# A change to a kernel

A Trainium2 kernel in raw Bass. Each change is traced through the code before it is run; then its result is given, and at the end why.

## The inputs

From the reference program:

~~~python
D_MODEL = 1024
BATCH = 1
SEQ = 512
DEPTH = 2
CHUNK = 64
MEM_LEN = 256
N_A_LAYERS = DEPTH // 2
N_B_LAYERS = DEPTH - N_A_LAYERS
MEM_HEADS = 4
MEM_HEAD_DIM = 64
MEM_W = MEM_HEADS * MEM_HEAD_DIM
MAIN_W = D_MODEL - MEM_W
CONV_W = MAIN_W
CONV_K = 3
DIFF_HEAD_DIM = 64
DIFF_HEADS = MAIN_W // (2 * DIFF_HEAD_DIM)
DIFF_QK = DIFF_HEADS * DIFF_HEAD_DIM
ROPE_DIM = DIFF_HEAD_DIM // 4
ROPE_THETA = 500000.0
D_FF = 4 * D_MODEL
Q_BLOCK = 128
EPS = 1e-6
SUBLN_EPS = 1e-5
DEPTH_2 = 1
D_MIX = D_MODEL
CONV_CH = D_MIX // 2
CONV_GROUPS = 8
CONV_WIDTH = 31
SB_HEADS = 8
SB_HEAD_DIM = 64
SB_WIDTH = SB_HEADS * SB_HEAD_DIM
D_FF_2 = int(math.ceil((8 * D_MODEL / 3) / 256) * 256)
IN_COLS = 2 * CONV_CH + 3 * SB_WIDTH
_drawn_inputs = setup_inputs
def setup_inputs(seed=0):
    out = dict(first_inputs(seed))
    for name, value in second_inputs(seed + 1).items():
        if name != "x":
            out[name + "_2"] = value
    return out
def setup_inputs(seed=0):
    import zlib
    import numpy as np
    out = dict(_drawn_inputs(seed))
    spreads = {}
    factors = {'norm_mlp': 3.811,
     'b_q_norm': 8.0,
     'b_subln': 45.368,
     'kv_norm': 5.144,
     'k_norm': 8.0,
     'mem_norm': 8.0,
     'mem_q_norm': 8.0,
     'mem_k_norm': 8.0,
     'conv_b_2': 22.424,
     'conv_ln_g_2': 117.511,
     'conv_ln_b_2': 200.0,
     'g_pre_mix_2': 8.0,
     'attn_norm_g_2': 64.0,
     'g_post_mix_2': 31.494,
     'g_pre_ffn_2': 24.734,
     'g_post_ffn_2': 34.996}
    for name, (base, spread) in spreads.items():
        noise = np.random.default_rng([zlib.crc32(name.encode()), seed]).standard_normal(out[name].shape)
        drawn = base * np.exp(spread * noise) if base else spread * noise
        out[name] = __import__('jax').numpy.asarray(drawn.astype(out[name].dtype))
    for name, factor in factors.items():
        out[name] = (out[name] * factor).astype(out[name].dtype)
    return out
~~~

## The kernel

This version passes the check below. Parts that the changes do not touch are left out, as marked.

~~~python
import itertools
import math
import numpy as np
import concourse.bass as bass
from concourse import mybir
ALU = mybir.AluOpType
ACT = mybir.ActivationFunctionType
AX = mybir.AxisListType
F32 = mybir.dt.float32
F32R = mybir.dt.float32r
BF16 = mybir.dt.bfloat16
T = 512
# ... lines 13 to 22 left out
    parts, at = [], 0
# ... lines 24 to 64 left out
    def wait_ge(self, sem, value):
        if value > self.met.get(sem.name, 0):
            self.e.wait_ge(sem, value)
            self.met[sem.name] = value
class Chunk:
    def __init__(self, first, ks, n, tiles, at):
        self.first, self.ks, self.n, self.tiles, self.at = first, ks, n, tiles, at
        self.kts = [len(k) for k in ks]
        self.last = first + len(ks) - 1
def build(nc, cols, ins, out):
    sems = {}
    def S(name):
        if name not in sems:
            sems[name] = nc.alloc_semaphore(f"s_{name}")
        return sems[name]
# ... lines 80 to 92 left out
    banks = [nc.alloc_psum_tensor(f"ps{b}", [128, 512], F32) for b in range(8)]
# ... lines 94 to 100 left out
    CON = sb([128, 2 * 128 + 64])
# ... lines 102 to 113 left out
    ONES = CON[:, 128:256]
# ... lines 115 to 117 left out
        at = [r_off if off is None else off]
# ... lines 119 to 123 left out
        take.at = at
# ... lines 125 to 130 left out
    SL, CH = {}, {}
    n_at = [0]
    def slab(parts, r0, kt, gain=None):
        src, at = [], 0
# ... lines 135 to 139 left out
    def chunk(parts, ks, tiles=4, gain=None):
# ... lines 141 to 143 left out
        c = Chunk(first, ks, sum(p[2] for p in parts), tiles, n_at[0])
        n_at[0] += tiles - 1
# ... lines 146 to 149 left out
    for l in range(2):
        CH["mem", l] = chunk([(W["w_mem_kv"][l], 0, 512)], by(2), tiles=2)
    CH["qm"] = chunk([(W["a_w_in"][0], 2304, 256)], by(4))
    for j in range(6):
        for c, c0 in enumerate((768, 1536, 0)):
            SL["gate", 3 * j + c] = slab([(W["a_w_in"][0], c0 + j * 128, 128)], 0, 8)
    for l in range(2):
# ... lines 157 to 159 left out
        else:
# ... lines 161 to 165 left out
            CH["va"] = chunk([(wkv, 768, 512)], by(2), gain="kv")
            CH["o1", 0] = chunk([(wo, 0, 512)], [[6, 7], [4, 5]])
            CH["o1", 1] = chunk([(wo, 512, 512)], [[6, 7], [4, 5], [0, 1]])
            CH["o2", 0] = chunk([(wo, 0, 512)], [[0, 1], [2, 3]])
            CH["o2", 1] = chunk([(wo, 512, 512)], [[2, 3]])
        for g in range(4):
            for m in range(8):
                SL["up", l, 8 * g + m] = slab([(W["w_up"][l], (8 * g + m) * 128, 128)], 0, 8)
# ... lines 174 to 181 stand in the diff
    for x in IN_FIRST:
        in_tile(x)
# ... lines 184 to 190 stand in the diff
    FG = (8, 8, 6)
    F0 = (0, 8, 16)
    for g, f in enumerate(FG):
        for m in range(F0[g], F0[g] + f):
            SL["gt", m] = slab([(W["w_gate_2"][0], m * 128, 128)], 0, 8)
            SL["u2", m] = slab([(W["w_up_2"][0], m * 128, 128)], 0, 8)
        w = W["w_down_2"][0][F0[g] * 128:(F0[g] + f) * 128, :]
        if g < 2:
            CH["down2", g, 0] = chunk([(w, 0, 512)], by(2, f))
        DN = [(1, j) for j in range(f // 2)] if g < 2 else [(0, 0), (0, 1), (1, 0), (1, 1), (0, 2), (1, 2)]
        for n, j in DN:
            SL["down2", g, n, j] = slab([(w, 512 * n, 512)], 256 * j, 2)
# ... lines 203 to 205 left out
    def tile_of(c, t):
        return (S("w_used"), c.last + 1) if t == c.tiles - 1 else (S("n_tile"), c.at + t + 1)
# ... lines 208 to 226 left out
    def attention_steps(slots, u0, every, after=0):
# ... lines 228 to 250 left out
    PIECES = [(c, j, t) for c in ("qb", "kb", "qa", "ka", "va", ("o1", 0), ("o1", 1), ("o2", 0))
# ... lines 252 to 257 left out
    for c, buf, at in (("qb", "QB", 13), ("kb", "KB", 29), ("qa", "QA", 45), ("ka", "KA", 61)):
# ... lines 259 to 262 left out
    for t in range(4):
# ... lines 264 to 268 left out
        PLAN_B[77 + t].append(("ev", "va", t))
# ... lines 270 to 298 left out
    for t in range(4):
        PLAN_B[85 + t].append(("add", ("o1", 0), t))
        PLAN_B[97 + t].append(("add", ("o1", 1), t))
    CV_GROUPS = [range(0, 10), range(10, 20), range(20, 31)]
    TAPS = [(j, k) for j in range(3) for k in range(31)]
    PLAN_C = []
    for n, x in enumerate(IN_FIRST):
        PLAN_C += [("tile", x), ("w", SL["in", x] + 3), ("ev", x)]
        if n < 2:
            PLAN_C += [("lo", x)]
        else:
            PLAN_C += [("taps", 2), ("lo", x), ("taps", 1 if x[0] in "qk" else 2)]
    for j in range(4):
# ... lines 312 to 319 stand in the diff
            PLAN_C += [("ev", b[1])]
# ... lines 321 to 330 stand in the diff
            PLAN_C += [("va", u - 2)]
        PLAN_C += [("sp", u)]
        if u >= 1:
            PLAN_C += [("ex", u - 1)]
# ... lines 335 to 342 stand in the diff
            PLAN_C += [("kp", u - 2)]
        PLAN_C += [BEHIND[u]]
        if u < 5:
# ... lines 346 to 358 stand in the diff
    QK = [x for x in EV if x[0] != "g"]
    GATES = [x for x in EV if x[0] == "g"]
    PAIR_NORMS = [("pair", s[1]) if s[0] == "ps" else ("ln",) for s in PLAN_C if s[0] in ("ps", "ln_var")]
    assert PAIR_NORMS == [("pair", s[1]) if s[0] == "pr" else ("ln",) for s in PLAN_C if s[0] in ("pr", "ln_rs")]
    IN_7 = [s for s in PLAN_C if s[0] in ("cv", "pt", "ln_sub", "ln_var", "ln_mul") or s[0] == "tile" and s[1] in IN_LATER]
    class Mem:
        pass
    def numbered(m, plan, heads0):
# ... lines 367 to 393 left out
    A.quad, A.after = {}, {}
    for i, a in enumerate(A.head):
        A.quad[a] = i % 2
        A.after[a] = USE[("A",) + list(A.head)[i - 2]] + 1 if i >= 2 else 0
# ... lines 398 to 476 left out
    GL = take([128, 4, T + 30])
    GLH, GLL = take([128, T + 30], F32R), take([128, T + 30], F32R)
    CV = take([128, 4, T])
    T4 = take([128, 2, T])
# ... lines 481 to 506 left out
    def in_done(x):
        return (S("glu"), GLU.index(int(x[1])) + 1) if x[0] == "v" else (S("in_ev"), EV.index(x) + 1)
    def out_of_7(step):
        kind = step[0]
        if kind == "tile":
            return in_done(step[1])
        if kind == "cv":
            return S("cv_ev"), step[1] + 1
        if kind == "pt":
            return S("pair_n"), step[1] + 1
        if kind == "ln_var":
            return S("rs_v"), USE["ln",] + 1
        return S("ln_dve"), 4 if kind == "ln_sub" else 8
    def strip_done(name, n, t):
        if t == 3:
            return S("w_used"), (SL["out", n, 3] if name == "out" else SL["down2", 2, n, 2]) + 1
# ... lines 523 to 539 left out
    def gpsimd_program(e):
# ... lines 541 to 565 left out
        def rope(buf, t):
# ... lines 567 to 584 left out
            TTT(x2, x2, tr[:, :, 0:8], ALU.add).then_inc(S("roped"), 1)
# ... lines 586 to 601 left out
    def tensor_program(e):
        q = Lane(e)
        mm = e.matmul
        at = {"slab": 0}
        def next_slab():
            i = at["slab"]
            at["slab"] += 1
            q.wait_ge(S("w_lo"), 2 * i + 2)
            return i, WH[i % N_SPLIT], WL[i % N_SPLIT]
        def mm3(ps, lh, ll, rh, rl, start, stop, skip=False):
            k = dict(skip_group_check=True) if skip else {}
            mm(ps, lh, rh, start=start, stop=False, **k)
            mm(ps, lh, rl, start=False, stop=False, **k)
            return mm(ps, ll, rh, start=False, stop=stop, **k)
        def no_step(*a):
            pass
        def tile_t(xh, xl, job, bank, free, turn=no_step, step=no_step):
            i, wh, wl = next_slab()
# ... lines 620 to 628 left out
            m.then_inc(S("w_used"), 1)
            step(1)
        def tile_n(c, xh, xl, ready, b0, free, turn=no_step, step=no_step, behind=no_step, done=0):
            n, order = c.n, [k for ks in c.ks for k in ks]
            for j, ks in enumerate(c.ks):
                if j < done:
                    continue
                i, wh, wl = next_slab()
                for t in range(c.tiles):
# ... lines 638 to 645 left out
                    if t == c.tiles - 1:
                        m.then_inc(S("w_used"), 1)
# ... lines 648 to 660 left out
        def turn_first(src, job, tiles=4):
# ... lines 662 to 664 left out
        def turn_next(src, job, k, tiles=4):
# ... lines 666 to 674 left out
        def mem_step(m, kind, *a):
# ... lines 676 to 680 left out
            if kind == "kt":
                l, pr = a
# ... lines 683 to 686 left out
            elif kind == "qt":
# ... lines 688 to 691 left out
                for pr in range(2):
                    i = e.transpose(turns[:, 128 * pr:128 * pr + 128], m.q(a[0])[:, 128 * pr:128 * pr + 128], IDENT)
                i.then_inc(S(p + "b6"), 1)
            elif kind == "s":
                u, i, pr = a[0], a[0] // 2, a[0] % 2
                q.wait_ge(S(p + "b6_lo"), m.hi["qt", i] + 1)
                if m.l == 0:
                    q.wait_ge(S(p + "b6_lo"), m.hi["kt", 0, pr] + 1)
                else:
                    q.wait_ge(S("ma_b6_lo"), A.hi["kt", 1, pr] + 1)
                q.wait_ge(S(p + "exp"), 2 * u)
                for hh in range(2):
                    r = slice(64 * hh, 64 * hh + 64)
                    mm3(banks[m.lb + hh][:, 0:256], m.QMh[r, pr, 128 * i:128 * i + 128],
                        m.QMl[r, pr, 128 * i:128 * i + 128], KMh[m.l][r, pr, :], KMl[m.l][r, pr, :], True, True).then_inc(
# ... lines 707 to 713 left out
            elif kind == "v":
                u, pr = a[0], a[0] % 2
# ... lines 716 to 720 left out
                for hh in range(2):
                    c = slice(128 * pr + 64 * hh, 128 * pr + 64 * hh + 64)
# ... lines 723 to 727 left out
            elif kind == "o":
                i_ = a[0]
                q.wait_ge(S(p + "out"), 2 * i_ + 2)
                for pr in range(2):
                    i = e.transpose(turns[:, 128 * pr:128 * pr + 128], m.OM[:, i_ % 2, 128 * pr:128 * pr + 128], IDENT)
# ... lines 733 to 808 left out
        held = []
        def piece(c, j, t, ks):
            chunk = CH[c]
            if t == 0 and ks[0] == chunk.ks[j][0]:
                held[:] = next_slab()
            _, wh, wl = held
# ... lines 815 to 832 left out
            if k == chunk.ks[j][-1]:
                if t == 3:
                    m.then_inc(S("w_used"), 1)
                elif k == chunk.ks[-1][-1]:
                    m.then_inc(S("n_tile"), 1)
        def piece_free(c, t):
# ... lines 839 to 844 left out
            elif c == "va":
# ... lines 846 to 852 left out
        def head_sums(g):
            q.wait_ge(S("sub_sq"), g + 1)
            for t in range(4):
                m = mm(banks[B.lb][:, 256 + 2 * t:258 + 2 * t], OQ1[:, 128 * t:128 * t + 128], ONES[:, 0:2], start=True,
                       stop=True)
            return m
        def unit_step(kind, *a):
# ... lines 860 to 871 left out
            elif kind == "D":
# ... lines 873 to 885 left out
                for w in range(2):
# ... lines 887 to 891 left out
                    m = mm(banks[b][:, c0 + nk - 128:c0 + nk], IDB[:, :], CHB[:, :], start=False, stop=True)
# ... lines 893 to 899 left out
            elif kind == "V":
# ... lines 901 to 905 left out
                ph, pl = PTs[w]
                for kb in range(2 * w + 2):
                    vh, vl = values_of(g, kb)
                    m = mm3(banks[B.pb][:, 256 * w:256 * w + 256], vh, vl, ph[:, kb, :], pl[:, kb, :], kb == 0,
# ... lines 910 to 942 left out
        def in_free(n):
            if n < 4:
                q.wait_ge(S("res"), RES["mlp", 1] + 28 + n + 1)
            else:
                q.wait_ge(*in_done(IN_FIRST[n - 4]))
        def v2_slab(j):
            c = CH["v2"]
            _, wh, wl = next_slab()
            for t in range(4):
# ... lines 952 to 957 left out
                if t == 3:
                    m.then_inc(S("w_used"), 1)
# ... lines 960 to 962 left out
            i = IN_7.index(step)
            if i:
                q.wait_ge(*out_of_7(IN_7[i - 1]))
            else:
                q.wait_ge(S("vz_lo"), 4)
        def logits(u):
            z, p = u % 2, u // 2 % 3
            r = slice(64 * z, 64 * z + 64)
# ... lines 971 to 977 stand in the diff
                mm3(zap(z, c), KZh[r, p, 128 * c:128 * c + 128], KZl[r, p, 128 * c:128 * c + 128],
                    QZh[r, p, QS0[c]:T], QZl[r, p, QS0[c]:T], c != 3, False, skip=True)
                m = 256 if c == 3 else 128
                i = mm(zap(z, c)[:, 0:m], IDB[:, :], STB[:, 256 - m:256], start=False, stop=False,
                       skip_group_check=True)
                if c != 2:
                    i.then_inc(S("sb_s"), 1)
        def between(u):
            z = u % 2
            for half, part in enumerate((SPh, SPl)):
# ... lines 988 to 991 left out
                for b in (3, 2, 1, 0):
                    for c in range(b, 4):
                        lhs = NTRI if c == b else NONE_
                        i = mm(zap(z, b)[:, QS0[c] - QS0[b]:], lhs[:, :], part[:, OFF[c]:OFF[c] + T - QS0[c]],
                               start=False, stop=(c == 3 and half == 1), skip_group_check=True)
            i.then_inc(S("between"), 1)
        def values(u):
# ... lines 999 to 1001 left out
            q.wait_ge(S("keep"), u)
# ... lines 1003 to 1008 left out
        def conv_group(g):
            taps = CV_GROUPS[g]
            q.wait_ge(S("cv_g"), 1)
            for k in taps:
                q.wait_ge(S("diag"), 8 if g == 2 else 6 if k >= 16 else 2 * g + 2)
                x = slice(k, k + T)
                m = mm3(banks[7][:, :], DH[:, k % 16, :], DL[:, k % 16, :], GLH[:, x], GLL[:, x], k == taps[0],
                        k == taps[-1])
            m.then_inc(S("cv_used"), 1)
        def block_step(kind, *a):
# ... lines 1019 to 1021 left out
            if kind == "tile":
                n = IN_FIRST.index(a[0]) if a[0] in IN_FIRST else -1
# ... lines 1024 to 1028 left out
            elif kind == "v2":
# ... lines 1030 to 1032 left out
            elif kind == "bt":
                between(a[0])
            elif kind == "va":
                values(a[0])
            elif kind == "cv":
# ... lines 1038 to 1040 left out
            elif kind == "ps":
                q.wait_ge(S("pair_sq"), a[0] + 1)
                q.wait_ge(S("keep"), 2 * a[0] + 2)
                for t in range(4):
                    m = mm(banks[6][:, 2 * t:2 * t + 2], OQ[:, 128 * t:128 * t + 128], HALF[:, :], start=True, stop=True)
                m.then_inc(S("pair_ps"), 1)
            elif kind == "pt":
                q.wait_ge(S("pair_b"), a[0] + 1)
# ... lines 1049 to 1068 stand in the diff
                for t in range(4):
                    m = e.transpose(banks[7][:, 128 * t:128 * t + 128], LNR[:, t:t + 1].broadcast_to([128, 128]), IDENT)
                m.then_inc(S("ln_ps"), 1)
        def mixed_ready(k):
            if k < 4:
                q.wait_ge(S("mix_lo"), k + 1)
            else:
                q.wait_ge(S("pair_lo"), k - 3)
# ... lines 1077 to 1084 left out
            return m
        def out_strip(w, j, n, t):
            return strip(w, OUT_KS[j], t, 4 * n + t, M2h, M2l, mixed_ready, j == 0, j == 3)
        def out_first(tiles):
            if not held:
                held[:] = next_slab()
            for t in tiles:
                q.wait_ge(S("sb_exp"), 21 if t < 3 else 24)
# ... lines 1093 to 1098 stand in the diff
                for i, (n, j) in enumerate(order):
                    if t == 0:
                        w.append(next_slab())
                    m = step(w[i], j, n, t)
                    if t == 3:
                        m.then_inc(S("w_used"), 1)
                    elif i > 0:
                        m.then_inc(S(done), 1)
# ... lines 1107 to 1119 stand in the diff
                q.wait_ge(S("post_v"), 8)
            turn(X, "pre_ffn", k, ts, ts[-1] == 3)
        def ffn_free(g, n):
            if n < 4 and g == 0:
                q.wait_ge(S("post_v"), 2 * n + 1)
            elif n < 4:
                q.wait_ge(S("f_ev" if g == 1 else "f_sum"), n + 1)
            else:
                q.wait_ge(S("gate2"), 2 * F0[g] + n - 3)
        for g, f in enumerate(FG):
# ... lines 1130 to 1149 left out
            for n, j in ((1, 0), (1, 1), (1, 2), (1, 3)) if g < 2 else DN[:3]:
                w = next_slab()
                for t in range(4):
                    m = down_strip(w, j, n, t)
                m.then_inc(S("w_used"), 1)
        last_strips(DN[3:], down_strip, "d_tile")
    def scalar_program(e):
        q = Lane(e)
        act = e.activation
        at = {"hi": 0}
# ... lines 1160 to 1162 left out
        def weights(to, half=0):
            for x in range(at["hi"], 2 * min(to, NSLAB) + half):
                i, h = x // 2, x % 2
                _, kt, n, gain, k0 = slabs[i]
                a = slice(h * kt * n // 2, (h + 1) * kt * n // 2)
                q.wait_ge(S(f"w_raw{i % N_RAW}"), 16 * raw_loads(i))
                q.wait_ge(S("w_used"), i - N_SPLIT + 1)
                g = col(gain, k0 + h) if gain else 1.0
                act(WH[i % N_SPLIT][:, a], RAW[i % N_RAW][:, a], ACT.Copy, scale=g).then_inc(S("w_hi"), 1)
                at["hi"] = x + 1
        def square(src, job, t):
            q.wait_ge(*x_ready(job, t))
            q.wait_ge(S("sq"), SQN[job] + t)
            act(SQ[:, :], src[:, t, :], ACT.Square, accum_out=sums(job)[:, t:t + 1]).then_inc(S("sq"), 1)
# ... lines 1177 to 1183 left out
        def turn(job, dst, gain, k, tiles=4):
            q.wait_ge(S("turn_ps"), 8 * JOB[job] + k + 1)
            q.wait_ge(S("col"), 16)
            act(dst[:, k, 0:128 * tiles], banks[4 + k % 4][:, 0:128 * tiles], ACT.Copy, scale=col(gain, k)).then_inc(
# ... lines 1188 to 1191 left out
        def mem_step(m, kind, *a):
            p, step = m.pre, (kind,) + a
            turns = banks[m.tb]
            if kind == "na":
# ... lines 1196 to 1202 left out
                act(m.scratch[m.quad[a]], src.rearrange("p (h d) -> p h d", h=4), ACT.Square).then_inc(S("head_sq"), 1)
            elif kind == "nb":
                rsqrt((m.name,) + a, 4)
            elif kind in ("kt", "qt", "t", "o"):
                q.wait_ge(S(p + "b6"), m.bank6[step] + 1)
                if kind == "kt":
                    l, pr = a
                    act(KMh[l][:, pr, :], turns[:, 0:256], ACT.Copy, scale=col(f"memk{l}")).then_inc(S(p + "b6_hi"), 1)
# ... lines 1211 to 1219 left out
            elif kind == "x":
                u, i, pr = a[0], a[0] // 2, a[0] % 2
# ... lines 1222 to 1225 left out
                for hh in range(2):
                    sc = 0.125 if m.l == 0 else RQ["QB"][:, i, 4 + 2 * pr + hh:5 + 2 * pr + hh]
# ... lines 1228 to 1269 left out
        act(RB2[:, :], banks[7][:, :], ACT.Square).then_inc(S("rb2"), 1)
        def gate_hi(j):
            q.wait_ge(S("gate"), 3 * j + 3)
            q.wait_ge(S("w_used"), CH["mem", 1].last + 1)
            act(Bh[:, j, :], G[:, j % 2, :], ACT.Copy).then_inc(S("gate_hi"), 1)
        for n in range(18):
            for s in A.plan[2 * n]:
                mem_step(A, *s)
            weights(SL["gate", n] + 3)
# ... lines 1279 to 1289 left out
        def mlp(l):
# ... lines 1291 to 1296 left out
            weights(SL["up", l, 0] + 2)
# ... lines 1298 to 1301 left out
            def h_hi(m):
                q.wait_ge(S("relu2"), 32 * l + m + 1)
                before = CH["down", l, m // 8 - 1, 1] if m >= 8 else CH["wo", 0, 1] if l == 0 else CH["o2", 1]
                q.wait_ge(S("w_used"), before.last + 1)
                act(Bh[:, m % 8, :], T2[:, m % 2, :], ACT.Copy).then_inc(S("h_hi"), 1)
            for g in range(4):
                for m in range(8 * g, 8 * g + 8):
                    i = SL["up", l, m]
# ... lines 1310 to 1312 left out
                    q.wait_ge(S("w_used"), i + 1)
# ... lines 1314 to 1327 left out
        def unit_step(kind, *a):
# ... lines 1329 to 1336 left out
            elif kind == "ev":
# ... lines 1338 to 1341 left out
                if c == "va":
                    q.wait_ge(S("w_used"), CH["va"].first + 2)
# ... lines 1344 to 1357 left out
            elif kind == "na":
# ... lines 1359 to 1362 left out
                act(HSQB[:, 0:n, :], ROWS[buf][:, t, :].rearrange("p (h d) -> p h d", h=n), ACT.Square).then_inc(
# ... lines 1364 to 1407 left out
            elif kind == "O":
# ... lines 1409 to 1414 left out
                act(OQ1[:, :], OS[:, :], ACT.Square).then_inc(S("sub_sq"), 1)
# ... lines 1416 to 1443 left out
        weights(SL["in", "g0"] + 2)
# ... lines 1445 to 1448 left out
        def block_step(kind, *a):
            if kind == "w":
                weights(a[0])
            elif kind == "ev":
                x = a[0]
                if x == "g0":
                    spread(1)
                if x[0] == "g":
                    j = GATES.index(x)
                    q.wait_ge(*in_done(x))
                    act(T4[:, j % 2, :], T4[:, j % 2, :], ACT.Sigmoid).then_inc(S("sig"), 1)
                    if j == 3:
                        e.preload_act_table_set("natural_log_exp_and_others")
            elif kind == "lo" and a[0] == "v3":
                q.wait_ge(*in_done("v3"))
                act(GLH[:, :], GL[:, 3, :], ACT.Copy).then_inc(S("cv_h"), 1)
            elif kind == "lo" and a[0] in QK:
                x = a[0]
                i, p = QK.index(x), int(x[1]) % 3
                q.wait_ge(*in_done(x))
                act((QZh if x[0] == "q" else KZh)[:, p, :], QKS[:, i % 2, :], ACT.Copy).then_inc(S("qk_hi"), 1)
            elif kind == "v2_out":
                for t in range(4):
                    q.wait_ge(*tile_of(CH["v2"], t))
# ... lines 1473 to 1484 left out
            elif kind == "sl":
# ... lines 1486 to 1489 left out
            elif kind == "ex":
# ... lines 1491 to 1496 left out
            elif kind == "ah":
# ... lines 1498 to 1501 left out
            elif kind == "kp":
# ... lines 1503 to 1505 left out
                q.wait_ge(S("pair_n"), u // 2 - 1)
                act(OSs[u // 2 % 2][r, :], banks[6][r, :], ACT.Copy).then_inc(S("keep"), 1)
                if u % 2:
                    q.wait_ge(S("keep"), u + 1)
                    q.wait_ge(S("pair_ps"), u // 2)
                    act(OQ, OSs[u // 2 % 2][:, :], ACT.Square).then_inc(S("pair_sq"), 1)
            elif kind == "co" and a[0] == 0:
                q.wait_ge(S("cv_used"), 1)
# ... lines 1514 to 1519 stand in the diff
                    ACT.Copy).then_inc(S("pair_b"), 1)
            elif kind == "pl":
                p = a[0]
# ... lines 1523 to 1541 stand in the diff
                    e.preload_act_table_set("natural_log_exp_and_others")
        for step in PLAN_C:
            block_step(*step)
        def f_square(c, n, t, src):
            q.wait_ge(S("f_sq"), 8 * c + 2 * t + n)
            act(SQ[:, 0:512], src, ACT.Square, accum_out=FS[:, 2 * t + n:2 * t + n + 1]).then_inc(S("f_sq"), 1)
        for i in range(6):
            weights(SL["out", 0, 0] + i + 3)
        q.wait_ge(S("pair_lo"), 4)
# ... lines 1551 to 1555 left out
        weights(SL["gt", 0] + 1)
# ... lines 1557 to 1562 left out
        weights(SL["gt", 0] + 2)
# ... lines 1564 to 1566 left out
        def h2_hi(g, m):
            q.wait_ge(S("gate2"), 2 * m + 2)
            q.wait_ge(S("w_used"), SL["gt", F0[g]])
            act(Bh[:, m - F0[g], :], T6[:, m % 2, :], ACT.Copy).then_inc(S("h2_hi"), 1)
        for g, f in enumerate(FG):
            for m in range(F0[g], F0[g] + f):
                weights(SL["gt", m] + 3)
# ... lines 1574 to 1578 left out
                act(T5[:, m % 2, :], T5[:, m % 2, :], ACT.Silu).then_inc(S("silu"), 1)
                weights(SL["u2", m] + 3)
# ... lines 1581 to 1604 left out
    def vector_program(e):
        q = Lane(e)
        tt, ts, stt = e.tensor_tensor, e.tensor_scalar, e.scalar_tensor_tensor
        at = {"lo": 0}
        def weights(to, half=0):
            for x in range(at["lo"], 2 * min(to, NSLAB) + half):
                i, h = x // 2, x % 2
                _, kt, n, gain, k0 = slabs[i]
# ... lines 1613 to 1615 left out
                if gain:
                    stt(lo, raw, col(gain, k0 + h), hi, ALU.mult, ALU.subtract).then_inc(S("w_lo"), 1)
# ... lines 1618 to 1620 left out
        def rsqrt_a(use, src, n, scale, eps):
            u = USE[use]
            q.wait_ge(S("rs_n"), 3 * (u - 4) + 3)
            ts(SM[:, u % 4, 0:n], src, scale, eps, ALU.mult, ALU.add).then_inc(S("rs_v"), 1)
        def rsqrt_b(use, dst, n):
# ... lines 1626 to 1632 left out
            stt(dst, r, 1.5, g, ALU.add, ALU.mult).then_inc(S("rs_n"), 1)
# ... lines 1634 to 1637 left out
        def turn(job, hi, lo, gain, k, tiles=4):
            q.wait_ge(S("turn_hi"), 8 * JOB[job] + k + 1)
            n = 128 * tiles
            stt(lo[:, k, 0:n], banks[4 + k % 4][:, 0:n], col(gain, k), hi[:, k, 0:n].bitcast(F32), ALU.mult,
                ALU.subtract).then_inc(S("turn_lo"), 1)
        def mem_step(m, kind, *a):
            p, step = m.pre, (kind,) + a
            turns = banks[m.tb]
            if kind in ("na", "nb"):
# ... lines 1647 to 1649 left out
                if kind == "na":
                    q.wait_ge(S("head_sq"), h + 1)
                    e.tensor_reduce(st[:, 4:8], m.scratch[z], AX.X, ALU.add).then_inc(S("head_sum"), 1)
# ... lines 1653 to 1659 left out
            elif kind in ("kt", "qt", "t", "o"):
                q.wait_ge(S(p + "b6_hi"), m.hi[step] + 1)
                if kind == "kt":
                    l, pr = a
                    stt(KMl[l][:, pr, :], turns[:, 0:256], col(f"memk{l}"), KMh[l][:, pr, :].bitcast(F32), ALU.mult,
# ... lines 1665 to 1675 left out
            elif kind == "s":
                u, i, pr = a[0], a[0] // 2, a[0] % 2
# ... lines 1678 to 1685 left out
                else:
                    q.wait_ge(S("rs_n"), 3 * USE["B", "QB", i] + 3)
                    stt(M[:, 2:4], M[:, 0:2], -1.0, RQ["QB"][:, i, 4 + 2 * pr:6 + 2 * pr], ALU.mult, ALU.mult).then_inc(
# ... lines 1689 to 1694 left out
            elif kind == "v":
                u, i, pr = a[0], a[0] // 2, a[0] % 2
# ... lines 1697 to 1701 left out
                tt(m.OM[:, i % 2, 128 * pr:128 * pr + 128].rearrange("p (h d) -> p h d", h=2),
                   banks[m.pb][:, 128 * pr:128 * pr + 128].rearrange("p (h d) -> p h d", h=2),
# ... lines 1704 to 1750 left out
        for n in range(18):
# ... lines 1752 to 1754 left out
            weights(SL["gate", n] + 3)
            ps = banks[n % 4][:, :]
            q.wait_ge(S("w_used"), SL["gate", n] + 1)
            q.wait_ge(S("spread"), 1)
            if c == 0:
                q.wait_ge(S("rb2"), 1)
                q.wait_ge(S("gate"), 3 * j - 4)
                tt(U1[:, z, :], ps, RB2[:, :], ALU.mult).then_inc(S("gate"), 1)
            elif c == 1:
                q.wait_ge(S("gate"), 3 * j + 1)
                q.wait_ge(S("conv3"), 4 * (j - 1))
                tt(U3[:, z, 2:T + 2], ps, U1[:, z, :], ALU.mult).then_inc(S("gate"), 1)
            else:
# ... lines 1768 to 1772 left out
                tt(G[:, z, :], ps, Y[:, z, :], ALU.mult).then_inc(S("gate"), 1)
# ... lines 1774 to 1777 left out
            if c == 1:
# ... lines 1779 to 1781 left out
                for k in (1, 2):
                    q.wait_ge(S("conv3"), 4 * j + k)
                    stt(Y[:, z, :], U3[:, z, k:k + T], col("conv3", 6 * k + j), Y[:, z, :], ALU.mult, ALU.add).then_inc(
# ... lines 1785 to 1789 left out
        def into_residual(c, n, base, job, behind=None):
            for j in range(len(c.kts)):
                weights(c.first + j + 3)
            for t in range(4):
                x = X[:, t, 512 * n:512 * n + 512]
                ps = banks[(4, 0)[n] + t][:, :]
                q.wait_ge(*tile_of(c, t))
                q.wait_ge(S("res"), base + 4 * n + t - 7)
                if job is None:
                    tt(x, ps, x, ALU.add).then_inc(S("res"), 1)
                else:
                    q.wait_ge(S("rms2"), int(job[-1]) + 1)
                    stt(x, ps, rms2(job, t, 1), x, ALU.mult, ALU.add).then_inc(S("res"), 1)
# ... lines 1803 to 1808 left out
        def mlp(l, behind=None):
# ... lines 1810 to 1813 left out
            weights(SL["up", l, 0] + 2)
# ... lines 1815 to 1820 left out
            for g in range(4):
                for m in range(8 * g, 8 * g + 8):
                    weights(SL["up", l, m] + 3)
# ... lines 1824 to 1845 left out
        for k in range(2):
# ... lines 1847 to 1849 left out
            e.tensor_reduce(LAM[:, 256 + k:257 + k], LAM[:, a], AX.X, ALU.add).then_inc(S("lam_s"), 1)
        def unit_step(kind, *a):
# ... lines 1852 to 1858 left out
            elif kind == "ev":
                c, t = a
                if c in ("kb", "va"):
                    q.wait_ge(S("v_hi"), (4 if c == "va" else 0) + t + 1)
# ... lines 1863 to 1865 left out
                elif c == "qb" and t == 3:
# ... lines 1867 to 1869 left out
                    ts(LAM[:, 261:262], LAM[:, 260:261], LAM_INIT, -1.0, ALU.add, ALU.mult).then_inc(S("lam_d"), 1)
                    ts(LAM[:, 262:263], col("subln"), 1.0 - LAM_INIT, None, ALU.mult).then_inc(S("lam_d"), 1)
            elif kind == "na":
# ... lines 1873 to 1877 left out
                e.tensor_reduce(st, HSQB[:, 0:n, :], AX.X, ALU.add).then_inc(S("head_sum"), 1)
# ... lines 1879 to 1926 left out
            elif kind == "M":
# ... lines 1928 to 1930 left out
                stt(E, E, B.MX[:, u % 4, 6:7], E2[:, u % 2, 0:128 * (u % 4 + 1)], ALU.mult, ALU.add).then_inc(S("df_c"), 1)
# ... lines 1932 to 1950 left out
            elif kind == "add":
                c, t = a
                add_out(c, t)
        def add_out(c, t):
# ... lines 1955 to 1959 left out
            tt(x, banks[t if c == ("o2", 1) else 4 + t][:, :], x, ALU.add).then_inc(S("res"), 1)
        for c, ps in ((1, PTs[0]), (3, PTs[1])):
            for x in ps:
# ... lines 1963 to 1980 left out
        weights(SL["in", "g0"] + 2)
# ... lines 1982 to 1985 left out
        e.memset(GL[:, :, 0:30], 0.0).then_inc(S("edge"), 1)
# ... lines 1987 to 1990 left out
        def taps(n):
            nonlocal done
            for i in range(done, min(done + n, len(TAPS))):
                j, k = TAPS[i]
                done = i + 1
                q.wait_ge(S("glu"), GLU.index(j) + 1)
                q.wait_ge(S("tap"), i)
                if k == 0:
                    ts(CV[:, j, :], GL[:, j, 0:T], col("convw", j), col("convb", j), ALU.mult, ALU.add).then_inc(
                        S("tap"), 1)
                else:
                    stt(CV[:, j, :], GL[:, j, k:k + T], col("convw", 4 * k + j), CV[:, j, :], ALU.mult, ALU.add).then_inc(
                        S("tap"), 1)
        def tile_out(x):
            ps = banks[IN_FIRST.index(x) % 4 if x in IN_FIRST else 7][:, :]
            q.wait_ge(S("w_used"), SL["in", x] + 1)
            q.wait_ge(S("spread"), 2)
            if x[0] == "g":
# ... lines 2009 to 2011 left out
                tt(T4[:, j % 2, :], ps, RB[:, :], ALU.mult).then_inc(S("in_ev"), 1)
            elif x[0] == "v":
                j = GATES.index("g" + x[1])
                q.wait_ge(S("sig"), j + 1)
                tt(T4[:, j % 2, :], T4[:, j % 2, :], RB[:, :], ALU.mult).then_inc(S("sig_r"), 1)
                q.wait_ge(S("sig_r"), j + 1)
                q.wait_ge(S("edge"), 2)
                tt(GL[:, int(x[1]), 30:30 + T], ps, T4[:, j % 2, :], ALU.mult).then_inc(S("glu"), 1)
            else:
                i = QK.index(x)
                q.wait_ge(S("qk_lo"), i - 1)
                stt(QKS[:, i % 2, :], ps, 0.125 if x[0] == "q" else 1.0, RB[:, :], ALU.mult, ALU.mult).then_inc(
                    S("in_ev"), 1)
        def diagonals(g):
            taps = CV_GROUPS[g]
            for part in ([k for k in taps if k < 16], [k for k in taps if k >= 16]):
                if not part:
                    continue
                n, k0 = len(part), part[0] % 16
                q.wait_ge(S("w_used"), SL["in", "k3"] + 1)
# ... lines 2032 to 2036 left out
                for dst, w in ((DH, CWH[:, at].bitcast(F32)), (DL, CWL[:, at])):
                    tt(dst[:, k0:k0 + n, :], eye, w.unsqueeze(2).broadcast_to([128, n, 128]), ALU.mult).then_inc(
                        S("diag"), 1)
        def block_step(kind, *a):
            if kind == "w":
                weights(a[0])
            elif kind == "dg":
# ... lines 2044 to 2046 left out
            elif kind == "taps":
                taps(a[0])
            elif kind == "lo" and a[0] == "v3":
                q.wait_ge(S("cv_h"), 1)
                tt(GLL[:, :], GL[:, 3, :], GLH[:, :].bitcast(F32), ALU.subtract).then_inc(S("cv_g"), 1)
# ... lines 2052 to 2062 left out
            elif kind == "sp":
                u = a[0]
                q.wait_ge(S("sb_l"), u + 1)
                for b in range(3):
                    o = slice(ZOF[b], ZOF[b] + ZN[b])
                    stt(LN_[:, o], banks[3 * (u % 2) + b][:, 0:ZN[b]], 0.0, LN_[:, o], ALU.max, ALU.add).then_inc(S("sp"), 1)
            elif kind == "sl":
# ... lines 2070 to 2076 left out
            elif kind == "co" and a[0] > 0:
                q.wait_ge(S("cv_used"), a[0] + 1)
                q.wait_ge(S("cv_ev"), a[0])
                tt(CV[:, 3, :], banks[7][:, :], CV[:, 3, :], ALU.add).then_inc(S("cv_ev"), 1)
            elif kind == "ps":
                q.wait_ge(S("pair_ps"), a[0] + 1)
                rsqrt_a(("pair",) + a, banks[6][:, 0:8], 8, 1.0 / 64, EPS)
            elif kind == "pr":
                q.wait_ge(S("pair_t"), a[0])
                rsqrt_b(("pair",) + a, HST[:, 0:8], 8)
            elif kind == "pt":
                p = a[0]
                q.wait_ge(S("pair_t"), p + 1)
                q.wait_ge(S("pair_lo"), p)
                stt(TN, banks[7][:, :], col("attng", p), OSs[p % 2][:, :], ALU.mult, ALU.mult).then_inc(S("pair_n"), 1)
            elif kind == "pl":
# ... lines 2093 to 2102 stand in the diff
            elif kind == "ln_rs":
                rsqrt_b(("ln",), LNR, 4)
            elif kind == "ln_mul":
                q.wait_ge(S("ln_ps"), 3)
                for j in range(4):
                    tt(CV[:, j, :], banks[7][:, :], CV[:, j, :], ALU.mult).then_inc(S("ln_dve"), 1)
            elif kind == "ll":
                j = a[0]
                q.wait_ge(S("mix_hi"), j + 1)
                tt(M2l[:, j, :], CV[:, j, :], M2h[:, j, :].bitcast(F32), ALU.subtract).then_inc(S("mix_lo"), 1)
        for step in PLAN_C:
            block_step(*step)
        for i in range(6):
            weights(SL["out", 0, 0] + i + 3)
        def post_a(c, t):
            a = FS[:, 2 * t:2 * t + 1]
            q.wait_ge(S("f_sq"), 8 * c + 2 * t + 2)
            if c == 0:
                tt(a, a, FS[:, 2 * t + 1:2 * t + 2], ALU.add).then_inc(S("post_s"), 1)
            else:
                stt(a, a, FS[:, 2 * t + 1:2 * t + 2], rms2("pre_ffn", t, 1), ALU.add, ALU.mult).then_inc(S("post_s"), 1)
# ... lines 2124 to 2137 left out
        def post_add(c, t, h):
            o = slice(512 * h, 512 * h + 512)
            q.wait_ge(S("post_v"), 8 * c + 2 * t + h + 1)
            tt(X[:, t, o], TF[:, t, o], X[:, t, o], ALU.add).then_inc(S("post_dve"), 1)
# ... lines 2142 to 2152 left out
        weights(SL["gt", 0] + 1)
        for k in range(4):
            turn("pre_ffn", Ah, Al, "pre_ffn", k)
        weights(SL["gt", 0] + 2)
# ... lines 2157 to 2165 left out
        for g, f in enumerate(FG):
            for m in range(F0[g], F0[g] + f):
                z = m % 2
                weights(SL["gt", m] + 3)
                n = 2 * (m - F0[g])
                q.wait_ge(S("spread"), 3)
                q.wait_ge(S("w_used"), SL["gt", m] + 1)
# ... lines 2173 to 2176 left out
                weights(SL["u2", m] + 3)
                q.wait_ge(S("w_used"), SL["u2", m] + 1)
                q.wait_ge(S("silu"), m + 1)
# ... lines 2180 to 2182 left out
            if g < 2:
# ... lines 2184 to 2186 left out
                if g == 1:
                    for t in range(4):
                        q.wait_ge(*tile_of(c, t))
                        q.wait_ge(S("f_ev"), t + 1)
                        tt(F[:, t, :], banks[t][:, :], F[:, t, :], ALU.add).then_inc(S("f_sum"), 1)
# ... lines 2192 to 2195 left out
        def last_sum(t):
            q.wait_ge(*strip_done("down2", 0, t))
            q.wait_ge(S("f_sum"), t + 1)
            tt(F[:, t, :], banks[t][:, :], F[:, t, :], ALU.add).then_inc(S("f_sum"), 1)
# ... lines 2200 to 2234 left out
~~~

## The check

Each version is built for the chip and then run in the instruction-level simulator with its race detector on. The run must end, and the outputs must be finite and agree with the reference within bounds. A version can fail by a data race, a semaphore race, a deadlock, NaN or inf, wrong values, a read of memory that it has not written, or a refusal by the build. The simulator fills memory that was never written with NaN and refuses most reads of bytes that still belong to an earlier tile.

## Change 1, to the kernel above

~~~diff
--- before.py
+++ after.py
@@ -174,8 +174,8 @@
             for n in range(2):
                 CH["down", l, g, n] = chunk([(W["w_down"][l][1024 * g:1024 * g + 1024, :], 512 * n, 512)], by(2))
     w2 = W["w_in_2"][0]
-    IN_FIRST = ["g0", "v0", "g3", "v3", "g1", "v1", "g2", "v2", "q0", "k0", "q1", "k1"]
-    IN_LATER = ["q2", "k2", "q3", "k3"]
+    IN_FIRST = ["g0", "v0", "g3", "v3", "g1", "v1", "g2", "v2", "q0", "k0", "q1", "k1", "q2"]
+    IN_LATER = ["k2", "q3", "k3"]
     IN_COL = {"v": 0, "g": 512, "q": 1024, "k": 1536}
     def in_tile(x):
         SL["in", x] = slab([(w2, IN_COL[x[0]] + 128 * int(x[1]), 128)], 0, 8)
@@ -184,7 +184,7 @@
     CH["v2"] = chunk([(w2, 2048, 512)], by(2))
     for x in IN_LATER:
         in_tile(x)
-    OUT_KS = [[4, 5], [6, 7], [0, 1], [2, 3]]
+    OUT_KS = [[4, 5], [0, 1], [2, 3], [6, 7]]
     OUT = [(0, 0), (0, 1), (0, 2), (1, 0), (1, 1), (1, 2), (0, 3), (1, 3)]
     for n, j in OUT:
         SL["out", n, j] = slab([(W["w_out_2"][0], 512 * n, 512)], 128 * OUT_KS[j][0], 2)
@@ -312,8 +312,8 @@
         PLAN_C += [("v2", j), ("w", CH["v2"].first + min(j, 2) + 3)]
         if j == 3:
             PLAN_C += [("v2_out",)]
-        PLAN_C += [("taps", 3)]
-    BEHIND = [("tile", x) for x in IN_LATER] + [("cv", g) for g in range(3)] + [("ln_sub",)]
+        PLAN_C += [("taps", 5)]
+    BEHIND = [("tile", x) for x in IN_LATER] + [("cv", g) for g in range(3)] + [("ln_sub",), ("none",)]
     for u in range(8):
         b = BEHIND[u - 1] if u else ("", "")
         if b[0] == "tile":
@@ -321,10 +321,14 @@
         elif b[0] == "cv":
             PLAN_C += [("co", b[1])]
         PLAN_C += [("lg", u), ("taps", 2)]
+        if u == 7:
+            PLAN_C += [("ln_dv",)]
         if u >= 4:
             PLAN_C += [("pt" if u % 2 else "ps", u // 2 - 2)]
         if BEHIND[u][0] == "cv":
-            PLAN_C += [("dg", u - 4)]
+            PLAN_C += [("dg", u - 3)]
+        if u == 6:
+            PLAN_C += [("ln_add",)]
         if u >= 1:
             PLAN_C += [("bt", u - 1)]
         if u >= 2:
@@ -335,8 +339,11 @@
         if b[0] == "tile":
             PLAN_C += [("lo", b[1])]
         if u >= 4 and u % 2 == 0:
-            PLAN_C += [("pr", u // 2 - 2)]
-        PLAN_C += [("taps", 2), ("sl", u)]
+            PLAN_C += [("pr", u // 2 - 2), ("px", u // 2 - 2)]
+        PLAN_C += [("taps", 2)]
+        if u == 7:
+            PLAN_C += [("ln_q", 0), ("ln_q", 1)]
+        PLAN_C += [("sl", u)]
         if u >= 1:
             PLAN_C += [("ah", u - 1), ("at", u - 1)]
         if u >= 2:
@@ -346,13 +353,12 @@
             PLAN_C += [("w", CH["v2"].last + min(u, 3) + 4)]
         if u >= 4 and u % 2:
             PLAN_C += [("pl", u // 2 - 2)]
-        PLAN_C += [("taps", 1 if u < 4 else 4 if u < 6 else 100)]
-    PLAN_C += [("bt", 7), ("ps", 2), ("va", 6), ("ex", 7), ("pr", 2), ("o", (0, 1, 2)), ("ah", 7), ("at", 7), ("kp", 6),
-               ("ln_var",), ("pt", 2), ("ln_rs",), ("va", 7), ("kp", 7), ("pl", 2), ("ps", 3), ("pr", 3), ("ln_mul",),
-               ("o", (3,)), ("pt", 3), ("silu", 0), ("pl", 3)]
-    for j in range(1, 4):
-        PLAN_C += [("silu", j), ("ll", j - 1)]
-    PLAN_C += [("ll", 3)]
+        PLAN_C += [("taps", 1 if u < 3 else 3)]
+    PLAN_C += [("ln_q", 2), ("ln_q", 3), ("bt", 7), ("ps", 2), ("ln_qa",), ("o", (0,)), ("va", 6), ("ex", 7), ("ah", 7),
+               ("at", 7), ("kp", 6), ("ln_var",), ("pr", 2), ("o", (1,)), ("ln_rs",), ("px", 2), ("ln_mul",), ("va", 7),
+               ("o", (2,)), ("silu", 0), ("ll", 0), ("pt", 2), ("kp", 7), ("ps", 3), ("silu", 1), ("ll", 1), ("o", (3,)),
+               ("silu", 2), ("pl", 2), ("ll", 2), ("silu", 3), ("ll", 3), ("w", SL["out", 0, 0] + 4), ("os", 0, 1, (0, 1, 2, 3)),
+               ("pr", 3), ("px", 3), ("os", 0, 2, (0, 1)), ("pt", 3), ("pl", 3), ("os", 0, 2, (2, 3))]
     PAIR_SUMS = {4: 1, 2: 0, 6: 2}
     EV = [s[1] for s in PLAN_C if s[0] == "tile" and s[1][0] != "v"]
     GLU = [int(s[1][1]) for s in PLAN_C if s[0] == "tile" and s[1][0] == "v"]
@@ -971,7 +977,7 @@
             q.wait_ge(S("qk_lo"), 2 * (u // 2) + 2)
             q.wait_ge(S("sb_exp"), 3 * (u - 1))
             if u == 0:
-                q.wait_ge(*in_done("k1"))
+                q.wait_ge(*in_done("q2"))
             if u == 1:
                 q.wait_ge(S("vz_lo"), 4)
             for c in range(4):
@@ -1049,20 +1055,15 @@
                 for t in range(4):
                     m = e.transpose(banks[7][:, 128 * t:128 * t + 128], TN[:, 128 * t:128 * t + 128], IDENT)
                 m.then_inc(S("pair_t"), 1)
+            elif kind == "os":
+                out_slab(*a)
             elif kind == "ln_sub":
-                for j in range(4):
-                    if j == 3:
-                        q.wait_ge(S("cv_ev"), len(CV_GROUPS))
-                    else:
-                        q.wait_ge(S("tap"), 31 * j + 31)
-                    m = mm(banks[7][:, :], ONES, CV[:, j, :], start=j == 0, stop=j == 3)
-                m.then_inc(S("ln_ps"), 1)
+                q.wait_ge(S("ln_s"), 3)
+                mm(banks[7][:, :], ONES, T4[:, 0, :], start=True, stop=True).then_inc(S("ln_ps"), 1)
             elif kind == "ln_var":
+                q.wait_ge(S("ln_q"), 7)
                 for t in range(4):
-                    for j in range(4):
-                        q.wait_ge(S("ln_act"), j + 1)
-                        m = mm(banks[7][:, 2 * t:2 * t + 2], GL[:, j, 128 * t:128 * t + 128], ONES[:, 0:2], start=j == 0,
-                               stop=j == 3)
+                    m = mm(banks[7][:, 2 * t:2 * t + 2], GL[:, 0, 128 * t:128 * t + 128], ONES[:, 0:2], start=True, stop=True)
                 m.then_inc(S("ln_ps"), 1)
             elif kind == "ln_mul":
                 q.wait_ge(S("rs_n"), 3 * USE["ln",] + 3)
@@ -1093,6 +1094,16 @@
                 m = out_strip(held, 0, 0, t)
                 if t == 3:
                     m.then_inc(S("w_used"), 1)
+        def out_slab(n, j, tiles):
+            if tiles[0] == 0:
+                held[:] = next_slab()
+            for t in tiles:
+                if n == 1 and t >= 2:
+                    q.wait_ge(S("pair_n"), 4)
+                    q.wait_ge(S("keep"), 8)
+                m = out_strip(held, j, n, t)
+                if t == 3:
+                    m.then_inc(S("w_used"), 1)
         def last_strips(order, step, done):
             w = []
             for t in range(4):
@@ -1107,13 +1118,8 @@
         held.clear()
         for step in PLAN_C:
             block_step(*step)
-        q.wait_ge(S("pair_n"), 4)
-        q.wait_ge(S("keep"), 8)
-        for n, j in OUT[1:5]:
-            w = next_slab()
-            for t in range(4):
-                m = out_strip(w, j, n, t)
-            m.then_inc(S("w_used"), 1)
+        for n, j in OUT[3:5]:
+            out_slab(n, j, range(4))
         last_strips(OUT[5:], out_strip, "o_tile")
         for k, ts in ((0, (0, 1, 2)), (1, (0, 1, 2)), (2, (0, 1, 2)), (0, (3,)), (1, (3,)), (2, (3,)), (3, (0, 1, 2, 3))):
             if k == 3:
@@ -1514,6 +1520,7 @@
                 act(CV[:, 3, :], banks[7][:, :], ACT.Identity, bias=col("convb", 3)).then_inc(S("cv_ev"), 1)
             elif kind == "pr":
                 rsqrt(("pair",) + a, 8)
+            elif kind == "px":
                 q.wait_ge(S("rs_n"), 3 * USE["pair", a[0]] + 3)
                 q.wait_ge(S("pair_lo"), a[0])
                 act(TN.rearrange("p (a b) -> p a b", a=8), HST[:, 0:8].unsqueeze(2).broadcast_to([128, 8, 64]),
@@ -1523,19 +1530,13 @@
                 q.wait_ge(S("pair_n"), p + 1)
                 q.wait_ge(S("w_used"), SL["in", "k3"] + 1)
                 act(M2h[:, 4 + p, :], TN, ACT.Copy).then_inc(S("pair_hi"), 1)
-            elif kind == "ln_sub":
-                q.wait_ge(S("tap"), len(TAPS))
-                q.wait_ge(S("cv_g"), 1)
-                for j in range(4):
-                    q.wait_ge(S("ln_dve"), j + 1)
-                    act(GL[:, j, 0:T], CV[:, j, :], ACT.Square).then_inc(S("ln_act"), 1)
             elif kind == "ln_rs":
                 rsqrt(("ln",), 4)
             elif kind == "silu":
                 j = a[0]
                 q.wait_ge(S("ln_dve"), j + 5)
                 act(CV[:, j, :], CV[:, j, :], ACT.Silu, bias=col("lnb", j), scale=col("lng", j)).then_inc(S("ln_act"), 1)
-                q.wait_ge(S("ln_act"), j + 5)
+                q.wait_ge(S("ln_act"), j + 1)
                 q.wait_ge(S("cv_used"), len(CV_GROUPS))
                 act(M2h[:, j, :], CV[:, j, :], ACT.Copy).then_inc(S("mix_hi"), 1)
                 if j == 3:
@@ -2093,10 +2094,27 @@
                 p = a[0]
                 q.wait_ge(S("pair_hi"), p + 1)
                 tt(M2l[:, 4 + p, :], TN, M2h[:, 4 + p, :].bitcast(F32), ALU.subtract).then_inc(S("pair_lo"), 1)
-            elif kind == "ln_sub":
+            elif kind == "ln_add":
+                q.wait_ge(S("tap"), len(TAPS))
+                tt(T4[:, 0, :], CV[:, 0, :], CV[:, 1, :], ALU.add).then_inc(S("ln_s"), 1)
+                q.wait_ge(S("ln_s"), 1)
+                tt(T4[:, 0, :], CV[:, 2, :], T4[:, 0, :], ALU.add).then_inc(S("ln_s"), 1)
+                q.wait_ge(S("ln_s"), 2)
+                q.wait_ge(S("cv_ev"), len(CV_GROUPS))
+                tt(T4[:, 0, :], CV[:, 3, :], T4[:, 0, :], ALU.add).then_inc(S("ln_s"), 1)
+            elif kind == "ln_dv":
                 q.wait_ge(S("ln_ps"), 1)
                 for j in range(4):
                     stt(CV[:, j, :], banks[7][:, :], -1.0 / 512, CV[:, j, :], ALU.mult, ALU.add).then_inc(S("ln_dve"), 1)
+            elif kind == "ln_q":
+                j = a[0]
+                q.wait_ge(S("ln_dve"), j + 1)
+                q.wait_ge(S("cv_g"), 1)
+                tt(GL[:, j, 0:T], CV[:, j, :], CV[:, j, :], ALU.mult).then_inc(S("ln_q"), 1)
+            elif kind == "ln_qa":
+                for j in range(1, 4):
+                    q.wait_ge(S("ln_q"), j + 3)
+                    tt(GL[:, 0, 0:T], GL[:, j, 0:T], GL[:, 0, 0:T], ALU.add).then_inc(S("ln_q"), 1)
             elif kind == "ln_var":
                 q.wait_ge(S("ln_ps"), 2)
                 rsqrt_a(("ln",), banks[7][:, 0:8:2], 4, 1.0 / 512, EPS)
~~~

### Trace

1. Hunks, in order.
 - `IN_FIRST` gains "q2" (13 entries); `IN_LATER` becomes k2, q3, k3. This touches slab order, `in_ev` and banks 0 and 7.
 - `OUT_KS` becomes [4,5],[0,1],[2,3],[6,7].
 - Taps per v2 step go from 3 to 5. `BEHIND` gains ("none",), and `dg` takes u-3.
 - New steps are `ln_dv`, `ln_add`, `px`, `ln_q`, `ln_qa` and `os`. The tail of `PLAN_C` is rewritten.
 - `logits(0)` waits for q2 instead of k1.
 - Tensor: `ln_sub` is one matmul on T4[:,0]; `ln_var` is four matmuls on GL[:,0]; `out_slab` is new.
 - Scalar: `px` is split from `pr`, the squares are gone, and the `ln_act` target becomes j+1.
 - Vector: sums go into T4, squares into GL, with new semaphores `ln_s` and `ln_q`.

2. q2 in the first group. Its index is 12, so `tile_out` reads bank 12%4=0. `in_free(12)` waits `in_done(IN_FIRST[8])`, which is q0, the previous user of bank 0. `logits(0)` writes a bank that q2 used; `in_done("q2")` closes it, and since `in_ev` follows Vector order it covers k1 too. QK order stays q0,k0,q1,k1,q2,k2,q3,k3, so the `qk_lo` counts hold: lg 4 wants 6, lg 6 wants 8.

3. Does q3, now one unit earlier, overwrite QZ[0] under head 1? Tile q3 is BEHIND[1], issued after lg 1 on the tensor queue, and the Trainium skill (TensorE) states that matmuls complete in program order. The Scalar copy waits `in_done("q3")`, so lg 0 and lg 1 have read. K3 follows lg 2 in the same way.

4. Slab slots. With v2's last slab as L: k2=L+1, q3=L+2, k3=L+3, out=L+4 to L+11. At u=3, `weights(L+7)` now converts slab L+6, which waits `w_used` ≥ L+7-N_SPLIT. N_SPLIT itself is left out. If it were 2, the wait would need L+5, meaning out slab 0, which stands behind `sb_exp` 21: a deadlock. But `last_strips(OUT[5:])` holds three slabs at once before any is released, so N_SPLIT is at least 3. Then L+4 suffices, and k3 gives it at BEHIND[2].

5. `("w", SL["out",0,0]+4)` converts L+7, needing L+5: o(3). Tensor reaches o(3) after ps 3, which needs kp 7 on Scalar, placed before this `w`. Slabs L+5 and L+6 for os were already converted at u=2 and u=3. The later loop: L+9 needs os(0,2) done, L+10 needs (1,0), L+11 needs (1,1); none of these waits on anything Scalar does after the loop.

6. Taps. IN_FIRST gives 6*4+5*3=39, v2 gives 20 (59), u=0..2 gives 15 (74), u=3 makes 81, u=4 makes 88, u=5 reaches 93. So all taps are issued before `ln_add` at u=6. The j=1 taps begin after 31, well past the eviction of v1, so Vector does not wait on itself.

7. Convolution. BEHIND has 3+3+1+1=8 entries; cv 0,1,2 are at u=3,4,5, `dg` 0,1,2 in the same units, co 0,1,2 at u=4,5,6. `diagonals` waits `w_used` ≥ k3+1, met at u=2. The `diag` totals of 2, 6 and 8 match `conv_group`. The slot-reuse waits in `diagonals` are left out and unchanged.

8. Bank 7 order from IN_7: k2,q3,k3,cv0,cv1,pt0,cv2,ln_sub,pt1,ln_var,ln_mul,pt2,pt3. Each waits for its predecessor: pt1 waits `ln_dve` 4, and Vector's `ln_dv` precedes its pt 1 at u=7. `ln_var` waits `pair_n` 2; `ln_mul` waits `rs_v`; pt2 waits `ln_dve` 8. No cycle appears.

9. LayerNorm sums. `ln_add` waits tap 93, then `ln_s` 1, then `ln_s` 2 with `cv_ev` 3; `ln_sub` waits `ln_s` 3. T4[:,0] was last used by the v evictions; Vector waited `glu` 4 for the j=2 taps, and `sig` before that. `ln_dv` overwrites CV after `ln_ps` 1, so after the adds.
 OQ and TN are views declared in left-out lines; whether either lies in T4 is not visible. Were OQ T4[:,0], ps 1 would be covered by Vector's wait `pair_ps` 2 just before `ln_add`, and kp 5 by values(5) behind `ln_sub`. TN is not decided here.

10. Variance. `ln_q` j waits `ln_dve` j+1 and `cv_g` 1, so the GLH and GLL reads of GL[:,3] are past. Four squares, then adds at 4, 5, 6 give 7; `ln_var` waits 7. Each of its four matmuls starts and stops on its own columns, so a clearing start hurts no open partial sum. The result equals the old sum over j.

11. `ln_act` formerly counted four squares first. Those are gone, silu 0 makes 1, and the wait j+1 matches. No other printed line waits on it; left-out lines cannot be judged. The removed square step also waited tap and `cv_g`; `ln_add` and `ln_q` now carry both.

12. Norm order: ps/ln_var is pair0, pair1, pair2, ln, pair3; pr/ln_rs is the same, so the assert holds. HST: pr 3 waits `pair_t` 3, after px 2 was read into TN and transposed. TN: px 3 waits `pair_lo` 3, and pl 2 stands before it.

13. Tail cycle test. Scalar: ex7, ah7, kp6, pr2, ln_rs, px2, silu0, kp7, silu1, silu2, pl2, silu3, w, pr3, px3, pl3. Tensor: bt7, ps2, o0, va6, ln_var, o1, ln_mul, va7, o2, pt2, ps3, o3, os(0,1), os(0,2) for tiles 0 and 1, pt3, os(0,2) for tiles 2 and 3. Vector: ln_q2, ln_q3, ps2, ln_qa, at7, ln_var, pr2, ln_rs, ln_mul, ll0, pt2, ps3, ll1, pl2, ll2, ll3, w, pr3, pt3, pl3. o0 needs `pair_lo` 2 (pl 1, u=7) and `sb_exp` 21. va7 needs keep from kp6. kp7 needs va7, which needs only `at 7` and ln_mul. Vector ll1 needs silu1, past kp7. os(0,1) needs `mix_lo` 2, os(0,2) needs 4. All waits point backwards.

14. Output strips. Slabs are taken as (0,0),(0,1),(0,2),(1,0),(1,1), matching OUT. `os 0 2 (2,3)` reuses `held`, taken at (0,1). n=0 uses banks 0 to 3. For n=1, banks 4 and 5 are free since o3 waited `sb_exp` 24; tiles 2 and 3 (banks 6, 7) wait `pair_n` 4 and `keep` 8, which imply the reads of ps 3 and pt 3. OUT_KS covers 0..7 once, and the slab rows come from `OUT_KS[j][0]`, so the pairing holds.

15. Weighing. No certain fault appears. The riskiest new access is `ln_add` writing T4[:,0]; for the gate tiles the `glu` 4 wait closes it, while a hidden alias with TN or a hidden `ln_act` wait remains open. The expectation is a pass.

Verdict before the run: it passes the check (chance of passing: 80 in 100).

### Result

The version passed the check. It also gave the right result on a Trainium2 chip.

## Why change 1 passed

A near version deadlocked:

~~~text
DeadlockException: Deadlock detected!
simulate(): machine quiescent with 9 timeline(s) still parked — deadlock:
  Core 0: DVE waits for PE, PE waits for DVE.
  Core 0: DVE is stuck at I-12469 (EventSemaphore, just before kernel.py:2092): s_pair_t (Sem167) is 1 and must be >= 2. PE I-7472 (Matmult, kernel.py:1056) would add 1, but comes 4 instructions after I-7468, where PE is stuck; 2 more instructions would add to it.
  Core 0: PE is stuck at I-7468 (EventSemaphore, just before kernel.py:1056): s_ln_dve (Sem171) is 0 and must be >= 4. DVE I-12472 (TensorScalarPtr, kernel.py:2108) would add 1, but comes 2 instructions after I-12469, where DVE is stuck; 7 more instructions would add to it.
[cut]
~~~

From that version to this one:

~~~diff
--- before.py
+++ after.py
@@ -322,4 +322,6 @@
             PLAN_C += [("co", b[1])]
         PLAN_C += [("lg", u), ("taps", 2)]
+        if u == 7:
+            PLAN_C += [("ln_dv",)]
         if u >= 4:
             PLAN_C += [("pt" if u % 2 else "ps", u // 2 - 2)]
@@ -328,6 +330,4 @@
         if u == 6:
             PLAN_C += [("ln_add",)]
-        if u == 7:
-            PLAN_C += [("ln_dv",)]
         if u >= 1:
             PLAN_C += [("bt", u - 1)]
~~~

The tightest place is bank 7 around unit 7. `IN_7` follows plan order and puts `("pt", 1)` straight after `("ln_sub",)`, so Tensor's pt 1 first waits for `out_of_7(IN_7[i - 1])`, which is `ln_dve` 4. Vector raises that only in `ln_dv`.

Vector's own pt 1 waits `q.wait_ge(S("pair_t"), p + 1)`, that is 2, which Tensor's pt 1 must post. Vector therefore has to issue `ln_dv` before pt 1. The added `if u == 7:` block stands just above the `pt`/`ps` line and does this.

`ln_dv` itself waits only for `ln_ps` 1. That comes from the `ln_sub` matmul behind unit 6, which needs `ln_s` 3 from `ln_add`, earlier on Vector.

The near version had the same block after pt 1. Its message shows the cycle: DVE stuck with `s_pair_t` 1 of 2, PE stuck with `s_ln_dve` 0 of 4, and the supplier of each lying behind the other's wait. I-12472 comes 2 instructions after I-12469; I-7472 comes 4 after I-7468. The rule comes from the code and the message: a wait cannot be met by an instruction behind it on its own queue. The Trainium skill (PSUM) calls the Vector queue strict FIFO.

The trace in hindsight. The forecast was right. Step 8 decided it: "Vector's `ln_dv` precedes its pt 1 at u=7" is the order the near version lacked, though the step gave it one line and did not follow the cycle that the reverse order makes.
Step 13 is false where it says va7 "needs only `at 7` and ln_mul": `q.wait_ge(S("keep"), u)` also asks for `keep` 7, from kp 6, as its own previous sentence says. kp 6 stands earlier on Scalar, so no cycle follows.
Recounted and correct: 39, 59, 74, 81, 88 and 93 taps; `diag` 2, 6, 8; `ln_q` 7.
Steps 4 and 5 inferred a split count of at least 3; steps 9 and 11 left open a TN alias and hidden `ln_act` waits. The simulator pass shows no fault there in that run, and the chip's result was right.

To carry over. When a step that frees a shared PSUM bank is moved in a plan walked by several engines, check that on the freeing engine it comes before any wait for the bank's next user.
